# A change to a kernel

A Trainium2 kernel in Tile for eight cores. Each change is traced through the code before it is run; then its result is given, and at the end why.

## The inputs

From the reference program:

~~~python
D_MODEL = 2048
BATCH = 1
SEQ = 512
DEPTH = 1
HEAD_DIM = 128
MIX_W = D_MODEL
RET_HEADS = (MIX_W // 2) // HEAD_DIM
RET_W = RET_HEADS * HEAD_DIM
RET_CHUNK = 128
DSA_HEADS = (MIX_W // 2) // HEAD_DIM
DSA_KV_HEADS = 2
DSA_W = DSA_HEADS * HEAD_DIM
DSA_KV_W = DSA_KV_HEADS * HEAD_DIM
IDX_HEADS = 16
IDX_DIM = 64
TOPK_MAX = 256
Q_BLOCK = 128
D_FF = 4 * D_MODEL
N_MOD = 6
IN_SPLITS = (RET_W, RET_W, RET_W, RET_W,
             DSA_W, DSA_KV_W, DSA_KV_W,
             IDX_HEADS * IDX_DIM, IDX_DIM, IDX_HEADS)
IN_WIDTH = sum(IN_SPLITS)
EPS = 1e-6
kernel_name = "hybrid_retention_dsa_adaln_block"
_drawn_inputs = setup_float32
def setup_float32(seed: int = 0) -> dict:
    key = jax.random.key(0)
    ks = jax.random.split(key, 16)
    nrm = jax.random.normal
    f32 = jnp.float32
    return {
        "x": nrm(ks[0], (BATCH, SEQ, D_MODEL), f32),
        "c": nrm(ks[1], (BATCH, D_MODEL), f32),
        "w_ada": nrm(ks[2], (DEPTH, D_MODEL, N_MOD * D_MODEL), f32) * (0.5 * D_MODEL ** -0.5),
        "b_ada": nrm(ks[3], (DEPTH, N_MOD * D_MODEL), f32) * 0.01,
        "norm1_g": 1.0 + 0.02 * nrm(ks[4], (DEPTH, D_MODEL), f32),
        "norm2_g": 1.0 + 0.02 * nrm(ks[5], (DEPTH, D_MODEL), f32),
        "w_in": nrm(ks[6], (DEPTH, D_MODEL, IN_WIDTH), f32) * (D_MODEL ** -0.5),
        "ret_beta": 1.0 + 0.02 * nrm(ks[7], (DEPTH, RET_W), f32),
        "q_norm_g": 1.0 + 0.02 * nrm(ks[8], (DEPTH, HEAD_DIM), f32),
        "k_norm_g": 1.0 + 0.02 * nrm(ks[9], (DEPTH, HEAD_DIM), f32),
        "idx_k_norm_g": 1.0 + 0.02 * nrm(ks[10], (DEPTH, IDX_DIM), f32),
        "dsa_beta": 1.0 + 0.02 * nrm(ks[11], (DEPTH, DSA_W), f32),
        "w_out": nrm(ks[12], (DEPTH, MIX_W, D_MODEL), f32) * (MIX_W ** -0.5),
        "w_mlp1": nrm(ks[13], (DEPTH, D_MODEL, D_FF), f32) * (D_MODEL ** -0.5),
        "w_mlp2": nrm(ks[14], (DEPTH, D_FF, D_MODEL), f32) * (D_FF ** -0.5),
    }
def setup_float32(seed=0):
    import zlib
    import numpy as np
    out = dict(_drawn_inputs(seed))
    spreads = {}
    factors = {'b_ada': 3.281,
     'norm1_g': 8.0,
     'norm2_g': 21.226,
     'ret_beta': 36.558,
     'q_norm_g': 8.0,
     'k_norm_g': 8.0,
     'idx_k_norm_g': 8.0,
     'dsa_beta': 25.912}
    for name, (base, spread) in spreads.items():
        noise = np.random.default_rng([zlib.crc32(name.encode()), seed]).standard_normal(out[name].shape)
        drawn = base * np.exp(spread * noise) if base else spread * noise
        out[name] = __import__('jax').numpy.asarray(drawn.astype(out[name].dtype))
    for name, factor in factors.items():
        out[name] = (out[name] * factor).astype(out[name].dtype)
    return out
def setup_inputs():
    return {k: jnp.asarray(v).astype(jnp.bfloat16) for k, v in setup_float32(0).items()}
~~~

## The kernel

This version passes the check below. Parts that the changes do not touch are left out, as marked.

~~~python
import numpy as np
import ml_dtypes
from concourse import bass, mybir
BF = mybir.dt.bfloat16
F16 = mybir.dt.float16
F32 = mybir.dt.float32
OP = mybir.AluOpType
AF = mybir.ActivationFunctionType
AX = mybir.AxisListType
ENG = mybir.EngineType
EPS = 1e-6
NEG = -1e30
LOW = -3e38
A8 = ("core_a", "core_b", "hbm")
def input_shard_spec():
    return {
        "w_out": (None, None, A8),
        "w_mlp1": (None, None, A8),
        "w_mlp2": (None, None, A8),
    }
def _tables():
    f4, bf, f2 = np.float32, ml_dtypes.bfloat16, np.float16
# ... lines 23 to 74 left out
def kernel(tc, ins, outs):
# ... lines 76 to 93 left out
    ):
        def T(shape, dt, name, pool_=per):
            return pool_.tile(shape, dt, name=name)
        def acc(name="acc"):
            return psa.tile([128, 512], F32, name=name, tag="acc")
        def scp(name="scp", dt=F32):
            return pss.tile([128, 512], dt, name=name, tag="sc")
        def mps(name="mps", dt=F32):
            return psm.tile([128, 512], dt, name=name, tag="m")
        def view(base, off, shape, dt):
            n = int(np.prod(shape[1:])) * (2 if dt == F32 else 1)
            ap = base[:, off : off + n]
            ap = ap if dt == BF else ap.bitcast(dt)
            if len(shape) == 3:
                ap = ap.rearrange("p (a b) -> p a b", a=shape[1])
            return ap
        arena = T([128, 32768], BF, "arena")
        U = [T([128, 4096], BF, f"U{h}") for h in range(2)]
# ... lines 112 to 115 left out
        aAG = [[arena[:, o : o + 4096].rearrange("p (r f) -> p r f", r=8) for o in aoff[h]] for h in range(2)]
# ... lines 117 to 121 left out
        outAG = [[U[h][:, 2048 * t : 2048 * (t + 1)].rearrange("p (r f) -> p r f", r=8) for t in range(2)] for h in range(2)]
        sc1AG = T([128, 8, 2], F32, "sc1AG")
        sh1AG = T([128, 8, 2], F32, "sh1AG")
        sh2AG = T([128, 8, 2], F32, "sh2AG")
# ... lines 126 to 128 left out
        wi1t = [b1.tile([128, 3, 4, 128], BF, name=f"wi1_{q}", offset=3072 * q) for q in range(4)]
        wad = [b1.tile([128, 16, 256], BF, name=f"wad{i}", offset=12288 + 8192 * i) for i in range(2)]
        wi2 = [b2.tile([128, 16, 128], BF, name=f"wi2_{i}", offset=4096 * i) for i in range(4)]
        xg = b2.tile([128, 16, 512], BF, name="xg", offset=16384)
# ... lines 133 to 138 left out
        ) as cc:
            nsem = [0]
            def AG(out, in_, pat="R p f -> S p R f"):
                s = cc.sems[nsem[0]]
                nsem[0] += 1
                inc = cc.remote_dma_broadcast_einops(out, in_, remote_sem=s, repeat=pat)
                cc.wait_inc(s, inc, acquire=[out])
            def A2A(out, in_):
                s = cc.sems[nsem[0]]
                nsem[0] += 1
                inc = cc.remote_dma_broadcast_einops(out, in_, remote_sem=s, rearrange="R p S f -> S p R f")
                cc.wait_inc(s, inc, acquire=[out])
            def after(ins_, dep):
                tc.add_manual_dep(ins_.ins, dep.ins.name, mybir.DependencyInfo(mybir.DependencyClass.Sync, mybir.DependencyReason.DATA))
# ... lines 153 to 163 left out
            D = T([128, 512], F32, "D")
# ... lines 165 to 175 left out
            def load_ada(m, tile):
                return sp(out=tile[:], in_=wada[:, :, bass.ds(pid * 256 + m * 2048, 256)])
            def load_x(q):
                return sp(out=x[q], in_=xin[:, :, 512 * q : 512 * (q + 1)])
            def load_wi1(q):
                ks = slice(4 * q, 4 * q + 4)
                sp(out=wi1t[q][:, 0], in_=win[:, ks, bass.ds(pid * 128 + 5632, 128)])
                sp(out=wi1t[q][:, 1], in_=win[:, ks, bass.ds(soff, 128)])
                sp(out=wi1t[q][:, 2], in_=win[:, ks, bass.ds(pid * 128 + 4096, 128)])
            def load_wi2(i, kh):
                ks = slice(8 * kh, 8 * kh + 8)
                return sp(out=wi2[i][:, ks, :], in_=win[:, ks, bass.ds(pid * 128 + 1024 * i, 128)])
# ... lines 188 to 220 left out
            def warmup(n):
                ps = mps("warm")
                for _ in range(n):
                    pe.matmul(ps[:], warm[:, 0:128], warm, start=True, stop=True)
# ... lines 225 to 228 left out
            act.activation(ce[:], cf[:], AF.Exp, scale=-1.0)
            dve.tensor_scalar(ce[:], ce[:], 1.0, None, op0=OP.add)
            cr = T([128, 16], F32, "cr")
            dve.reciprocal(cr[:], ce[:])
            cs = T([128, 16], F32, "cs")
            dve.tensor_tensor(cs[:], cc_raw[:], cr[:], op=OP.mult)
            chl = T([128, 16, 2], BF, "chl")
            dve.tensor_copy(chl[:, :, 0], cs[:])
            dve.tensor_tensor(chl[:, :, 1], cs[:], chl[:, :, 0], op=OP.subtract)
            colps = mps("colps", BF)
            pe.transpose(colps[:, 0:16], rowsA[:], idb[0:16, 0:16])
# ... lines 240 to 242 left out
            dve.tensor_copy(cols[:], colps[:, 0:28])
            dve.tensor_copy(id32[:], idb)
            dve.tensor_scalar(idE[:], id32[:], EPS, None, op0=OP.mult)
            n1c = cols[:, 0:16]
            mods = T([128, 6, 2], F32, "mods")
            def ada(m, wt_):
                ps = mps("adaps")
                for j in range(2):
                    for k in range(16):
                        pe.matmul(ps[:, 2 * j : 2 * j + 2], wt_[:, k, 128 * j : 128 * (j + 1)], chl[:, k, :], start=k == 0, stop=k == 15)
                sb = rot.tile([128, 4], F32, name="adasb", tag="adasb")
                dve.tensor_copy(sb[:], ps[:, 0:4])
                for j in range(2):
                    r_ = dve.scalar_tensor_tensor(mods[:, m, j : j + 1], sb[:, 2 * j : 2 * j + 1], cols[:, 16 + 6 * j + m : 17 + 6 * j + m], sb[:, 2 * j + 1 : 2 * j + 2], op0=OP.add, op1=OP.add)
                return r_
            m1 = ada(1, wad[0])
            AG(sc1AG[:], mods[:, 1, :])
            after(load_x(1), m1)
            load_wi1(1)
# ... lines 262 to 280 left out
            gpf = T([128, 16], F32, "gpf")
            psG, p_iq, p_sl, p_dq = acc("psG"), acc("p_iq"), acc("p_sl"), acc("p_dq")
            def xt(q):
                for kk in range(4):
                    k = 4 * q + kk
                    ps = scp("xtp", BF)
                    for a in range(4):
                        pe.transpose(ps[:, 128 * a : 128 * (a + 1)], x[q][:, a, 128 * kk : 128 * (kk + 1)], idb)
                    if kk % 2 == 0:
                        dve.tensor_copy(xT[:, k, :], ps[:])
                    else:
                        act.copy(xT[:, k, :], ps[:])
            ssq = T([128, 4], F32, "ssq")
            x2d = arena[:, 0:4096].rearrange("p (q a d) -> p a q d", q=2, a=4)
            def squares(aa):
                for a in aa:
                    junk = view(arena, 20480, [128, 1024], BF).rearrange("p (q d) -> p q d", q=2)
                    act.activation(junk, x2d[:, a], AF.Square, accum_out=ssq[:, a : a + 1])
            def gram(q):
                for k in range(4 * q, 4 * q + 4):
                    for a in range(4):
                        xa = xT[:, k, 128 * a : 128 * (a + 1)]
                        pe.matmul(psG[:, 128 * a : 128 * (a + 1)], xa, xa, start=(k == 8 and a == 0), stop=(k == 15 and a == 3))
            wlo = [view(U[1], 2048 * c, [128, 16, 128], F16) for c in range(2)]
            wd = b1.tile([128, 16, 128], F16, name="wd", offset=28672)
            whp = view(arena, 28672, [128, 32, 128], F16)
            def prep(q):
                for k in range(4 * q, 4 * q + 4):
                    w = wi1t[q]
                    wh = whp[:, 2 * k : 2 * k + 2, :]
                    act.activation(wh, w[:, 0:2, k % 4, :], AF.Copy, scale=gp[:, k : k + 1])
                    for c in (1, 0):
                        dve.scalar_tensor_tensor(wlo[c][:, k, :], w[:, c, k % 4, :], (gp, gpf)[c][:, k : k + 1], wh[:, c, :], op0=OP.mult, op1=OP.subtract)
            def mm_sl(q):
                for k in range(4 * q, 4 * q + 4):
                    pe.matmul(p_sl[:], wlo[1][:, k, :], xT[:, k, :], start=k == 0, stop=k == 15)
            def mm_hi(q):
                for k in range(4 * q, 4 * q + 4):
                    pe.matmul(p_iq[:], whp[:, 2 * k, :], xT[:, k, :], start=k == 0, stop=False)
            def mm_lo(q):
                for k in range(4 * q, 4 * q + 4):
                    pe.matmul(p_iq[:], wlo[0][:, k, :], xT[:, k, :], start=False, stop=False)
            def mk_wd(q):
                for k in range(4 * q, 4 * q + 4):
                    dve.tensor_scalar(wd[:, k, :], wi1t[k // 4][:, 2, k % 4, :], gp[:, k : k + 1], None, op0=OP.mult)
            def mm_dq(q):
                for k in range(4 * q, 4 * q + 4):
                    pe.matmul(p_dq[:], wd[:, k, :], xT[:, k, :], start=k == 0, stop=False)
            def make_xg(q):
                for k in range(4 * q, 4 * q + 4):
                    dve.tensor_scalar(xg[:, k, :], xT[:, k, :], gp[:, k : k + 1], None, op0=OP.mult)
            dg0 = view(arena, 4096, [128, 4, 128], F32)
            dg = T([128, 4, 128], F32, "dg")
            ms = T([128, 4], F32, "ms")
            rms_b, rms2 = (view(U[0], 1024 * i, [128, 512], F32) for i in range(2))
            xt(0)
            dve.scalar_tensor_tensor(gp[:], sc1AG[:].rearrange("p r j -> p (r j)"), 1.0, n1c, op0=OP.add, op1=OP.mult)
            dve.tensor_scalar(gpf[:], gp[:], ff, None, op0=OP.mult)
            sh1 = T([128, 16, 2], BF, "sh1")
            sh1f = sh1AG[:].rearrange("p r j -> p (r j)")
# ... lines 341 to 343 left out
            def biases(lo, blocks):
                n = len(blocks)
                ps = mps("biasps")
                for i, w in enumerate(blocks):
                    for k in range(16):
                        pe.matmul(ps[:, 2 * i : 2 * i + 2], w(k), sh1[:, k, :], start=k == 0, stop=k == 15)
                sb = rot.tile([128, 8], F32, name="biassb", tag="biassb")
                dve.tensor_copy(sb[:, 0 : 2 * n], ps[:, 0 : 2 * n])
                sv = sb[:, 0 : 2 * n].rearrange("p (i two) -> p i two", two=2)
                dve.tensor_tensor(bias[:, lo : lo + n], sv[:, :, 0], sv[:, :, 1], op=OP.add)
            def w1col(c):
                return lambda k: wi1t[k // 4][:, c, k % 4, :]
            prep(0)
            warmup(8)
# ... lines 358 to 363 left out
            make_xg(0)
            m0 = ada(0, wad[1])
            AG(sh1AG[:], mods[:, 0, :])
            make_xg(1)
            mm_sl(1)
# ... lines 369 to 373 left out
            act.activation(onesA[:], ones32[:], AF.Copy, scale=A1)
            act.activation(idA2[:], id32[:], AF.Copy, scale=A2)
            xt(3)
            mm_hi(1)
# ... lines 378 to 382 left out
            for a in range(4):
                dve.scalar_tensor_tensor(dg0[:, a, :], psG[:, 128 * a : 128 * (a + 1)], ssq[:, a : a + 1], id32[:], op0=OP.add, op1=OP.mult)
            prep(3)
            biases(0, [w1col(c) for c in range(3)])
            dve.tensor_tensor(bias[:, 1:2], bias[:, 1:2], f1, op=OP.mult)
            for h in range(2):
                sl_ = slice(256 * h, 256 * (h + 1))
                pe.matmul(rmsps[:, sl_], ones32[:], dg0[:, 2 * h : 2 * h + 2, :].rearrange("p a d -> p (a d)"), start=True, stop=True)
            for h in range(2):
                sl_ = slice(256 * h, 256 * (h + 1))
                act.activation(rms_b[:, sl_], rmsps[:, sl_], AF.Ln, scale=1.0 / 2048, bias=epsc[:])
                act.activation(rms_b[:, sl_], rms_b[:, sl_], AF.Exp, scale=0.5)
                dve.tensor_scalar(rms2[:, sl_], rmsps[:, sl_], 1.0 / 2048, EPS, op0=OP.mult, op1=OP.add)
            mm_sl(3)
            mm_lo(1)
            pss_ = [scp("msq_s0"), scp("msq_s1")]
            p_qk = [None, None]
            def gen_qk():
                for i in range(2):
                    p_qk[i] = acc(f"p_qk{i}")
                    for k in range(16):
                        pe.matmul(p_qk[i][:], wi2[i][:, k, :], xg[:, k, :], start=k == 0, stop=False)
                        yield
            g_qk = gen_qk()
            def fill(g, n):
                for _ in range(n):
                    if next(g, "end") == "end":
                        return
# ... lines 411 to 413 left out
            def own(ap):
                return ap.rearrange("p (b s j) -> p b s j", b=2, s=8)
            def tmp(name, bufs=2):
                return rot.tile([128, 256], F32, name=name, tag=name, bufs=bufs)
            class H:
                pass
            P = [H(), H()]
            def half(h):
                return slice(256 * h, 256 * (h + 1))
            def slot1a(h):
                o = P[h]
                o.vs = tmp("vs")
                dve.scalar_tensor_tensor(o.vs[:], rms_b[:, half(h)], bias[:, 1:2], p_sl[:, half(h)], op0=OP.mult, op1=OP.add)
                o.sq = rot.tile([128, 2, 256], BF, name="sqb", tag="sq")[:, 0, :]
                act.activation(o.sq, o.vs[:], AF.Square)
            def slot1c(h):
                pe.matmul(pss_[h][:, 0:256], idA2[:], rms2[:, half(h)], start=True, stop=False)
            def slot1b(h):
                pe.matmul(pss_[h][:, 0:256], onesA[:], P[h].sq, start=False, stop=True)
            def rs_of(ps):
                m2 = tmp("m2")
                act.activation(m2[:], ps[:, 0:256], AF.Ln)
                act.activation(m2[:], m2[:], AF.Exp, scale=-0.5)
                return m2
            def slot2(h):
# ... lines 439 to 442 left out
                hi = rot.tile([128, 256], F16, name="hi", tag="hi", bufs=1)
                dve.tensor_copy(hi[:], sv[:])
                r_ = dve.scalar_tensor_tensor(slot_in[h], hi[:], f6, sv[:], op0=OP.mult, op1=OP.add)
                AG(slotAG[h], slot_in[h].bitcast(BF))
                return r_
            def add_bias(pp, c, i):
                dve.tensor_scalar(dg[:, i, :], id32[:], bias[:, c : c + 1], None, op0=OP.mult)
                pe.matmul(pp[:], dg[:, i, :], rms_b, start=False, stop=True)
            def add_bias16(pp, c, i):
                dve.tensor_scalar(dgb[:, i, :], idb, bias[:, c : c + 1], None, op0=OP.mult)
                pe.matmul(pp[:], dgb[:, i, :], rb16[:], start=False, stop=True)
            def dq1(h):
                o = P[h]
                sq = rot.tile([128, 2, 256], BF, name="sqb", tag="sq")[:, 0, :]
                act.activation(sq, p_dq[:, half(h)], AF.Square)
                o.psd = mps("msq_d")
                pe.matmul(o.psd[:, 0:256], idE[:], rms2[:, half(h)], start=True, stop=False)
                pe.matmul(o.psd[:, 0:256], onesD[:], sq, start=False, stop=True)
            def slot_copy(h):
                k16 = a2aI[h].bitcast(F16)
                act.copy(k16[:, :, 64:96].rearrange("p s (b j) -> p b s j", b=2), own(slot_in[h]))
            def iq_out(h):
                iv = a2aI[h][:, :, 0:32].rearrange("p s (b j) -> p b s j", b=2)
                r_ = act.copy(iv, own(p_iq[:, half(h)]))
                A2A(a2aO[h][:], a2aI[h])
                return r_
            def q_out(h):
                m2 = rs_of(P[h].psd)
                k16 = a2aQI.bitcast(F16)
                qv = k16[:, :, 32 * h : 32 * h + 32].rearrange("p s (b j) -> p b s j", b=2)
                for b in range(2):
                    ts = slice(256 * h + 128 * b, 256 * h + 128 * (b + 1))
                    r_ = dve.scalar_tensor_tensor(
                        qv[:, b], p_dq[:, ts].rearrange("p (s j) -> p s j", s=8), gqk[:], own(m2[:])[:, b], op0=OP.mult, op1=OP.mult)
                return r_
# ... lines 478 to 488 left out
            slot2(1)
            mm_lo(3)
            add_bias(p_iq, 0, 1)
            slot_copy(0)
            slot_copy(1)
            mk_wd(1)
            iq_out(0)
            last = iq_out(1)
            dve.tensor_copy(rb16[:], rms_b)
            mk_wd(2)
            mk_wd(3)
            colps = scp("colps2", BF)
            pe.transpose(colps[:, 0:14], rowsC[:], idb[0:14, 0:14])
            colC = T([128, 14], F32, "colC")
            dve.tensor_copy(colC[:], colps[:, 0:14])
            dsab = colC[:, 0:8]
            retb, qg, kg, idxg = (colC[:, i : i + 1] for i in (8, 9, 10, 11))
            gqk = T([128, 1], F32, "gqk")
            dve.scalar_tensor_tensor(gqk[:], qg, 128 ** -0.5, kg, op0=OP.mult, op1=OP.mult)
            make_xg(2)
            make_xg(3)
            xo = T([128, 2, 512], BF, "xo")
            sp(out=xo[:], in_=xT[:, bass.ds(pid * 2, 2), :])
            bulk = []
            def throttled(d, n=3):
                if len(bulk) >= n:
                    after(d, bulk[-n])
                bulk.append(d)
            def load_ada2(m, t_):
                for kh in range(2):
                    throttled(sp(out=t_[:, 8 * kh : 8 * kh + 8, :], in_=wada[:, 8 * kh : 8 * kh + 8, bass.ds(pid * 256 + m * 2048, 256)]))
            for i in range(1, 4):
                for kh in range(2):
                    d_ = load_wi2(i, kh)
                    if i == 1 and kh == 0:
                        after(d_, last)
                    throttled(d_)
            throttled(sp(out=tcs[:], in_=dcs[:, :]))
            throttled(sp(out=D[:], in_=dpd[bass.ds(pid, 1), :, :].rearrange("o p f -> p (o f)")))
            w1h = [None, None]
            w1in = ins["w_mlp1"][0].rearrange("(k p) c -> p k c", p=128)
            def load_w1(i):
                w1h[i] = b1.tile([128, 16, 512], BF, name=f"w1_{i}", offset=16384 * i)
                for kh in range(4):
                    throttled(sp(out=w1h[i][:, 4 * kh : 4 * kh + 4, :], in_=w1in[:, 4 * kh : 4 * kh + 4, 512 * i : 512 * (i + 1)]))
            def w1(k, f):
                return w1h[f // 4][:, k, 128 * (f % 4) : 128 * (f % 4 + 1)]
            ik = view(U[1], 0, [128, 512], F32)
            vg = [view(U[1], 1024 + 512 * g, [128, 4, 128], F16) for g in range(2)]
            iqq = [view(U[1], 2048 + 512 * h, [128, 256], F32).rearrange("p (b r j) -> p b r j", b=2, r=8) for h in range(2)]
            qq = [view(U[1], 3072 + 256 * h, [128, 256], F16).rearrange("p (b r j) -> p b r j", b=2, r=8) for h in range(2)]
            orig = [view(arena, 20480 + 512 * h, [128, 256], F32) for h in range(2)]
            wk = [view(arena, 21504 + 512 * h, [128, 256], F32) for h in range(2)]
            L = [view(arena, 22528 + 256 * h, [128, 128], F32) for h in range(2)]
            Z = [view(arena, 23040 + 256 * h, [128, 128], F32) for h in range(2)]
            pool.memset(orig[1][:, 192:256], LOW)
            def ik1(h):
                o = P[h]
                o.psk = mps("psk")
                for i, r in enumerate((4, 5, 6)):
                    pe.matmul(o.psk[:, 0:256], selik, slot16[h][:, r, :], start=i == 0, stop=i == 2)
                o.sq = tmp("sq")
                act.activation(o.sq[:], o.psk[:, 0:256], AF.Square)
            def ik2(h):
                o = P[h]
                ps = mps("ikms")
                pe.matmul(ps[:, 0:256], blk, o.sq[:], start=True, stop=True)
                o.rs = tmp("m2")
                act.activation(o.rs[:], ps[:, 0:256], AF.Ln, bias=epsc[:])
                act.activation(o.rs[:], o.rs[:], AF.Exp, scale=-0.5)
            def ik3(h):
                dve.scalar_tensor_tensor(ik[:, half(h)], P[h].psk[:, 0:256], idxg, P[h].rs[:], op0=OP.mult, op1=OP.mult)
            def hw1(h):
                iv = a2aO[h][:, :, 0:32].rearrange("p r (b j) -> p b r j", b=2)
                act.copy(iqq[h], iv)
                a16 = a2aO[h][:].bitcast(F16)
                psw = scp("psw")
                for e in range(2):
                    for i, r in enumerate((4, 5, 6)):
                        pe.matmul(psw[:, 32 * e : 32 * e + 32], aselh[e], a16[:, r, 64:96], start=i == 0, stop=i == 2)
                P[h].psw = psw
            def qq_copy():
                a16 = a2aQ[:].bitcast(F16)
                for h in range(2):
                    act.copy(qq[h], a16[:, :, 32 * h : 32 * h + 32].rearrange("p r (b j) -> p b r j", b=2))
            def hw2(h):
                dve.tensor_tensor(S32[h][:, :, 0:16], P[h].psw[:, 0:64].rearrange("p (a j) -> p a j", a=4), mask16.unsqueeze(1).to_broadcast([128, 4, 16]), op=OP.mult)
            def scores(b, name):
                h, bb, nk = b // 2, b % 2, 128 * (b + 1)
                r_ = []
                for e in range(2):
                    pr = slice(64 * e, 64 * e + 64)
                    psc = scp("psc")
                    pe.matmul(psc[:, 0:nk], iqq[h][pr, bb].rearrange("p r j -> p (r j)"), ik[pr, 0:nk], start=True, stop=True)
                    r = tmp("vs") if b == 1 else b2.tile([128, 512], F32, name=f"r{name}{e}", offset=4096 * (b % 2) + 2048 * e)
                    act.activation(r[:, 0:nk], psc[:, 0:nk], AF.Relu)
                    r_.append(r)
                return r_
            def wsum(b, r_, pscore, g0):
                h, bb = b // 2, b % 2
                w = 64 * (b + 1)
                for hf in range(2):
                    po = pscore[32 * (g0 + hf) : 32 * (g0 + hf) + 32, 0:w]
                    for e in range(2):
                        pe.matmul(po, S32[h][:, 2 * e + bb, :], r_[e][:, w * hf : w * (hf + 1)], start=e == 0, stop=(e == 1 and hf == 0))
                    if hf == 1:
                        pe.matmul(po[:, w - 128 : w], sel16, cbt[:], start=False, stop=True)
            def gen_sort(h):
                G, W = ((64, 128), (128, 256))[h]
                for r in range(16):
                    src = orig[h] if r == 0 else wk[h]
                    dve.max(L[h][0:G, 8 * r : 8 * r + 8], src[0:G, 0:W])
                    if r < 15:
# ... lines 602 to 608 left out
                dve.tensor_reduce(thr[0:G, :], Z[h][0:G, :], axis=AX.X, op=OP.min)
                dve.tensor_scalar(mb[h][0:G, 0:W], orig[h][0:G, 0:W], thr[0:G, :], NEG, op0=OP.is_lt, op1=OP.mult)
                yield
            ydin = [T([128, 8, 2, 16], BF, f"ydin{h}") for h in range(2)]
            def vtrans(h):
                for g in range(2):
                    ps = mps("vtp", F16)
                    for c in range(2):
                        pe.transpose(ps[:, 128 * c : 128 * (c + 1)], slot16[h][:, 2 + g, 128 * c : 128 * (c + 1)], id16)
                    act.copy(vg[g][:, 2 * h : 2 * h + 2, :], ps[:, 0:256].rearrange("p (c d) -> p c d", c=2))
            def gen_dsa(b):
                h, bb, nk = b // 2, b % 2, 128 * (b + 1)
                psl = scp("psl")
                for g in range(2):
                    q = qq[h][:, bb, 4 * g : 4 * g + 4, :].rearrange("p r j -> p (r j)")
                    for hh in range(h + 1):
                        lo, hi = 256 * hh, min(nk, 256 * (hh + 1))
                        pe.matmul(psl[64 * g : 64 * g + 64, lo:hi], q, slot16[hh][:, g, 0 : hi - lo], start=hh == 0, stop=False)
                if b == 0:
                    pe.matmul(psl[:, 0:128], rep[0], cbt[:], start=False, stop=True)
                else:
                    w = nk // 2
                    g0 = 2 if b == 3 else 0
                    for hf in range(2):
                        pe.matmul(psl[:, w * hf : w * (hf + 1)], rep[g0 + hf], mb[h][:, 0:w], start=False, stop=hf == 1)
                nmx = rot.tile([128, 1], F32, name="nmx", tag="nmx")
                dve.tensor_reduce(nmx[:], psl[:, 0:nk], axis=AX.X, op=OP.max, negate=True)
                p = view(arena, 23552 + 512 * (b % 2), [128, 512], F16)
                sm = rot.tile([128, 1], F32, name="sm", tag="sm")
                act.activation(p[:, 0:nk], psl[:, 0:nk], AF.Exp, bias=nmx[:], accum_out=sm[:])
                yield
                rs = rot.tile([128, 1], F32, name="rs", tag="rs")
                dve.reciprocal(rs[:], sm[:])
                dve.tensor_scalar(p[:, 0:nk], p[:, 0:nk], rs[:], None, op0=OP.mult)
                yield
                pst = mps("pst", F16)
                for c in range(b + 1):
                    pe.transpose(pst[:, 128 * c : 128 * (c + 1)], p[:, 128 * c : 128 * (c + 1)], id16)
                pT = rot.tile([128, 512], F16, name="pT", tag="pT")
                act.copy(pT[:, 0:nk], pst[:, 0:nk])
                yield
                pso = mps("pso")
                for g in range(2):
                    for c in range(b + 1):
                        pe.matmul(pso[:, 64 * g : 64 * g + 64], vg[g][:, c, :], pT[:, 128 * c + 64 * g : 128 * c + 64 * g + 64], start=c == 0, stop=c == b)
                dve.tensor_tensor(ydin[h][:, :, bb, :], pso[:, 0:128].rearrange("p (h j) -> p h j", h=8), dsab.unsqueeze(2).to_broadcast([128, 8, 16]), op=OP.mult)
                yield
            rot_qk = [view(arena, 3072 + 512 * i, [128, 512], BF) for i in range(2)]
            rv16 = [view(arena, 1024 + 512 * i, [128, 512], BF) for i in range(2)]
            def rotate1(i):
                pp = p_qk[i]
                add_bias16(pp, 3 + i, 1 + i)
                act.copy(rv16[i], pp[:])
            swb = [view(arena, 6656 + 512 * i, [128, 512], BF) for i in range(2)]
            def rotate2(i):
                ps = mps("swp")
                pe.matmul(ps[:], swapm, rv16[i], start=True, stop=True)
                act.copy(swb[i], ps[:])
            def rotate3(i):
                dve.tensor_tensor(rv16[i], rv16[i], cos, op=OP.mult)
                dve.tensor_tensor(swb[i], swb[i], sin, op=OP.mult)
                dve.tensor_tensor(rot_qk[i], rv16[i], swb[i], op=OP.add)
            rv = view(arena, 4096, [128, 4, 128], F16)
            sg = view(arena, 4608, [128, 4, 128], F32)
            sge = view(arena, 5632, [128, 512], F32)
            rstdc = T([128, 4], F32, "rstdc")
            def bias_vg():
                for i in range(2):
                    dve.tensor_scalar(dgb[:, 3 + i, :], idb, bias[:, 5 + i : 6 + i], None, op0=OP.mult)
            pvg = [None] * 4
            def gen_vg():
                for a in range(4):
                    pvg[a] = acc(f"pvg{a}")
                    for k in range(16):
                        for i in range(2):
                            pe.matmul(pvg[a][:, 128 * i : 128 * (i + 1)], xg[:, k, 128 * a : 128 * (a + 1)], wi2[2 + i][:, k, :], start=(k == 0 and i == 0), stop=False)
                        if k % 2 == 1:
                            yield
                    pe.matmul(pvg[a][:, 0:256], rb16[:, 128 * a : 128 * (a + 1)], dgb[:, 3:5, :].rearrange("p a d -> p (a d)"), start=False, stop=True)
            def vg_out(a):
                act.activation(rv[:, a, :], pvg[a][:, 0:128], AF.Copy, scale=rstdc[:, a : a + 1])
                act.activation(sg[:, a, :], pvg[a][:, 128:256], AF.Copy, scale=rstdc[:, a : a + 1])
            def gate(h, st):
                lo = 256 * h
                sgf = sg.rearrange("p a d -> p (a d)")[:, lo : lo + 256]
                e_ = sge[:, lo : lo + 256]
                if st == 0:
                    dve.tensor_scalar(e_, sgf, -80.0, None, op0=OP.max)
                    act.activation(e_, e_, AF.Exp, scale=-1.0)
                    act.activation(e_, e_, AF.Ln, bias=1.0)
                    act.activation(e_, e_, AF.Exp, scale=-1.0)
                else:
                    dve.tensor_tensor(sgf, sgf, e_, op=OP.mult)
            sS = [view(arena, 6656 + (0, 512, 896, 1152)[i], [128, 512 - 128 * i], BF) for i in range(4)]
            def ret_scores(i):
                N = 512 - 128 * i
                ps = scp("psS")
                pe.matmul(ps[:, 0:N], rot_qk[1][:, 128 * i : 128 * (i + 1)], rot_qk[0][:, 128 * i : 512], start=True, stop=True)
                dve.scalar_tensor_tensor(sS[i], ps[:, 0:N], rstdc[:, i : i + 1], D[:, 0:N], op0=OP.mult, op1=OP.mult)
            yrin = [T([128, 256], BF, f"yrin{h}") for h in range(2)]
            def gen_ret(j):
                pso = mps("pso_r")
                for i in range(j + 1):
                    pe.matmul(pso[:, 0:128], sS[i][:, 128 * (j - i) : 128 * (j - i + 1)], rv[:, i, :], start=i == 0, stop=i == j)
                st = rot.tile([128, 6], F32, name="st", tag="st")
                mv = rot.tile([128, 2], F32, name="mv", tag="mv")
                dve.bn_stats(st[:], pso[:, 0:128])
                dve.bn_aggr(mv[:], st[:])
                lr = rot.tile([128, 1], F32, name="lr", tag="lr")
                act.activation(lr[:], mv[:, 1:2], AF.Ln, bias=mse[:, j : j + 1])
                act.activation(lr[:], lr[:], AF.Exp, scale=-0.5)
                sgr = rot.tile([128, 128], F32, name="sgr", tag="sgr")
                act.activation(sgr[:], sg[:, j, :], AF.Copy, scale=lr[:])
                yield
                y = rot.tile([128, 128], BF, name="y", tag="y")
                dve.scalar_tensor_tensor(y[:], pso[:, 0:128], mv[:, 0:1], sgr[:], op0=OP.subtract, op1=OP.mult)
                yield
                pst = scp("pst_r", BF)
                pe.transpose(pst[:, 0:128], y[:], idb)
                act.activation(yrin[j // 2][:, 128 * (j % 2) : 128 * (j % 2 + 1)], pst[:, 0:128], AF.Copy, scale=retb)
                if j % 2 == 1:
                    AG(yrAG[j // 2], yrin[j // 2][:])
                yield
            x1 = T([128, 2, 512], BF, "x1")
            rstd2 = [T([128, 2], F32, f"rstd2{h}") for h in range(2)]
            rms2b = [T([128, 256], F32, f"rms2b{h}") for h in range(2)]
            pm = [None, None]
            def wout_part(h, first, last_, rhs, k0):
                if first:
                    pm[h] = acc("pm")
                for j in range(2):
                    for k in range(8):
                        pe.matmul(pm[h][:, 256 * j : 256 * (j + 1)], wout[:, k0 + k, 128 * j : 128 * (j + 1)], rhs[:, k], start=(first and j == 0 and k == 0), stop=(last_ and j == 1 and k == 7))
            def wout_a(h):
                wout_part(h, h == 1, h == 0, yrAG[h], 0)
            def wout_b(h):
                wout_part(h, h == 0, h == 1, ydAG[h].rearrange("p c (h b j) -> p h b c j", h=8, b=2), 8)
# ... lines 746 to 753 left out
            ik1(1)
            psA = acc("pscoreA")
            r1 = scores(1, "a")
            mm_dq(2)
            ik2(1)
            wsum(1, r1, psA, 0)
            act.copy(orig[0][0:64, 0:128], psA[0:64, 0:128])
            g_sA = gen_sort(0)
            hw1(1)
            mm_dq(3)
            add_bias16(p_dq, 2, 0)
            wad2 = arena[:, 8192:12288].rearrange("p (k c) -> p k c", k=16)
            wsc2 = b1.tile([128, 16, 256], BF, name="wsc2", offset=16384)
            wsh2 = b1.tile([128, 16, 256], BF, name="wsh2", offset=24576)
            load_ada2(2, wad2)
            wo_in = ins["w_out"][0].rearrange("(k p) c -> p k c", p=128)
            for kh in range(2):
                throttled(sp(out=wout[:, 8 * kh : 8 * kh + 8, :], in_=wo_in[:, 8 * kh : 8 * kh + 8, :]))
            w1in = ins["w_mlp1"][0].rearrange("(k p) c -> p k c", p=128)
            w2in = ins["w_mlp2"][0].rearrange("(k p) c -> p k c", p=128)
            load_ada2(4, wsc2)
            load_ada2(3, wsh2)
            dq1(0)
            dq1(1)
            fill(g_sA, 1)
            ik3(1)
            hw2(1)
            fill(g_sA, 5)
            q_out(0)
            q_out(1)
            A2A(a2aQ[:], a2aQI)
            dve.tensor_reduce(ms[:], dg0, axis=AX.X, op=OP.add)
            dve.tensor_scalar(ms[:], ms[:], 1.0 / 2048, EPS, op0=OP.mult, op1=OP.add)
            dve.tensor_scalar(mse[:], ms[:], EPS, None, op0=OP.mult)
            act.activation(rstdc[:], ms[:], AF.Ln)
            act.activation(rstdc[:], rstdc[:], AF.Exp, scale=-0.5)
            fill(g_qk, 99)
            fill(g_sA, 99)
            biases(3, [lambda k, i=i: wi2[i][:, k, :] for i in range(2)])
            vtrans(0)
            qq_copy()
            rotate1(0)
            rotate1(1)
            d0, d1 = gen_dsa(0), gen_dsa(1)
            fill(d0, 1)
            fill(d1, 1)
            biases(5, [lambda k, i=i: wi2[i][:, k, :] for i in (2, 3)])
            rotate2(0)
            rotate2(1)
            ada(2, wad2)
            wg2 = arena[:, 8192:12288].rearrange("p (k c) -> p k c", k=16)
            load_ada2(5, wg2)
            load_w1(0)
            bias_vg()
            g_vg = gen_vg()
            fill(g_vg, 3)
            fill(d0, 2)
            fill(d1, 2)
            vtrans(1)
            fill(g_vg, 6)
            rotate3(0)
            rotate3(1)
            vg_out(0)
            fill(d0, 1)
            fill(d1, 1)
            AG(ydAG[0], ydin[0][:].rearrange("p h b j -> p (h b j)"))
            fill(g_vg, 9)
            vg_out(1)
            gate(0, 0)
            ret_scores(0)
            ret_scores(1)
            rr = [gen_ret(j) for j in range(4)]
            r2 = scores(2, "b")
            gate(0, 1)
            fill(rr[0], 1)
            fill(rr[1], 1)
            wout_b(0)
            psB = acc("pscoreB")
            wsum(2, r2, psB, 0)
            fill(rr[0], 2)
            fill(rr[1], 2)
            act.copy(orig[1][0:64, 0:192], psB[0:64, 0:192])
            r3 = scores(3, "c")
            ada(4, wsc2)
            ada(3, wsh2)
            AG(sh2AG[:], mods[:, 3, :])
            load_w1(1)
            wsum(3, r3, psB, 2)
            act.copy(orig[1][64:128, :], psB[64:128, 0:256])
            ada(5, wg2)
            gate1 = mods[:, 2, :]
            g2s = T([128, 2], F32, "g2s")
            dve.scalar_tensor_tensor(g2s[:], mods[:, 4, :], 1.0, colC[:, 12:14], op0=OP.add, op1=OP.mult)
            g_sB = gen_sort(1)
            w2c = [None] * 4
            def load_w2():
                for i in range(4):
                    w2c[i] = b2.tile([128, 16, 256], BF, name=f"w2_{i}", offset=8192 * i)
                    for kh in range(2):
                        throttled(sp(out=w2c[i][:, 8 * kh : 8 * kh + 8, :], in_=w2in[:, 16 * i + 8 * kh : 16 * i + 8 * kh + 8, :]))
            def w2(k):
                return w2c[k // 16][:, k % 16, :]
            def resid(h):
                hs = half(h)
                u = rot.tile([128, 2, 256], BF, name="u", tag="vs")
                sq = rot.tile([128, 2, 256], BF, name="sqx", tag="sq")
                for j in range(2):
                    dve.scalar_tensor_tensor(x1[:, j, hs], pm[h][:, 256 * j : 256 * (j + 1)], gate1[:, j : j + 1], xo[:, j, hs], op0=OP.mult, op1=OP.add)
                    act.activation(sq[:, j, :], x1[:, j, hs], AF.Square)
                    dve.tensor_scalar(u[:, j, :], x1[:, j, hs], g2s[:, j : j + 1], None, op0=OP.mult)
                AG(uAG[h], u[:].rearrange("p j t -> p (j t)"))
                ps = mps("ssqp")
                for t in range(2):
                    for j in range(2):
                        pe.matmul(ps[:, t : t + 1], sq[:, j, 128 * t : 128 * (t + 1)], onesb[:], start=j == 0, stop=j == 1)
                si = T([128, 2], F32, f"ssqi{h}")
                dve.tensor_copy(si[:], ps[:, 0:2])
                AG(ssqAG[h][:], si[:])
            def norm_x1(h):
                m = T([128, 2], F32, f"m{h}")
                dve.tensor_reduce(m[:], ssqAG[h][:].rearrange("p r t -> p t r"), axis=AX.X, op=OP.add)
                dve.tensor_scalar(m[:], m[:], 1.0 / 2048, EPS, op0=OP.mult, op1=OP.add)
                dve.reciprocal(rstd2[h][:], m[:])
                ln = T([128, 2], F32, f"ln{h}")
                act.activation(ln[:], m[:], AF.Ln)
                act.activation(ln[:], ln[:], AF.Exp, scale=0.5)
                ps = scp("rms2p")
                for t in range(2):
                    dve.tensor_scalar(dg[:, 2 * h + t, :], id32[:], ln[:, t : t + 1], None, op0=OP.mult)
                    pe.matmul(ps[:, 128 * t : 128 * (t + 1)], ones32[:], dg[:, 2 * h + t, :], start=True, stop=True)
                act.copy(rms2b[h][:], ps[:, 0:256])
            x1t = T([128, 4, 256], BF, "x1t")
            def x1_tok(h):
                for t in range(2 * h, 2 * h + 2):
                    ps = scp("x1tp", BF)
                    for j in range(2):
                        pe.transpose(ps[:, 128 * j : 128 * (j + 1)], x1[:, j, 128 * t : 128 * (t + 1)], idb)
                    act.copy(x1t[:, t, :], ps[:, 0:256])
            b2c = T([128, 8], F32, "b2c")
            def mlp1_mm(h, f):
                pz = acc("pz")
                for k in range(16):
                    pe.matmul(pz[:, 0:256], w1(k, f), uAG[h][:, k // 2, 256 * (k % 2) : 256 * (k % 2 + 1)], start=k == 0, stop=k == 15)
                return pz
            def mlp1_out(h, f, pz, ain):
                zz = rot.tile([128, 256], F32, name="zz", tag="m2")
                dve.scalar_tensor_tensor(zz[:], rms2b[h][:], b2c[:, f : f + 1], pz[:, 0:256], op0=OP.mult, op1=OP.add)
                dve.scalar_tensor_tensor(ain[:, f % 2, :], zz[:], 0.0, zz[:], op0=OP.max, op1=OP.mult)
                if f % 2 == 1:
                    AG(aAG[h][f // 2], ain[:].rearrange("p i t -> p (i t)"))
            def mlp1_half(h, hook):
                for f in range(8):
                    if f % 2 == 0:
                        ain = rot.tile([128, 2, 256], BF, name="ain", tag="ain", bufs=3)
                    pz = mlp1_mm(h, f)
                    hook(f, 0)
                    mlp1_out(h, f, pz, ain)
                    hook(f, 1)
            g2b = T([128, 256], F32, "g2b")
            def gen_mlp2(h, t):
                py = acc("py")
                for c in range(4):
                    for r in range(8):
                        for i in range(2):
                            pe.matmul(py[:, 0:256], aAG[h][c][:, r, 256 * i + 128 * t : 256 * i + 128 * (t + 1)], w2(8 * r + 2 * c + i), start=(c, r, i) == (0, 0, 0), stop=(c, r, i) == (3, 7, 1))
                        if r % 4 == 3:
                            yield
                o1 = rot.tile([128, 256], F32, name="o1", tag="m2")
                dve.scalar_tensor_tensor(o1[:], py[:, 0:256], rstd2[h][:, t : t + 1], g2b[:], op0=OP.mult, op1=OP.mult)
                ob = rot.tile([128, 256], BF, name="ob", tag="ob")
                dve.tensor_tensor(ob[:], o1[:], x1t[:, 2 * h + t, :], op=OP.add)
                AG(outAG[h][t], ob[:])
                r0 = 256 * h + 128 * t
                nc.sync.dma_start(out=outs[0][0, r0 : r0 + 128, :].rearrange("p (r f) -> p r f", r=8), in_=outAG[h][t])
            fill(g_sB, 1)
            wout_a(0)
            fill(g_sB, 2)
            resid(0)
            sh2 = T([128, 16], BF, "sh2")
            dve.tensor_copy(sh2[:], sh2AG[:].rearrange("p r j -> p (r j)"))
            def b2_half(lo):
                ps = mps("psb2")
                for f in range(4):
                    for k in range(16):
                        pe.matmul(ps[:, f : f + 1], w1(k, lo + f), sh2[:, k : k + 1], start=k == 0, stop=k == 15)
                dve.tensor_copy(b2c[:, lo : lo + 4], ps[:, 0:4])
            fill(g_vg, 99)
            vg_out(2)
            vg_out(3)
            gate(1, 0)
            b2_half(0)
            for i in range(2, 4):
                ret_scores(i)
            gate(1, 1)
            fill(g_sB, 2)
            fill(rr[2], 1)
            fill(rr[3], 1)
            d2, d3 = gen_dsa(2), gen_dsa(3)
            def hookA(f, st):
                if st == 0:
                    if f == 0:
                        norm_x1(0)
                    elif f == 1:
                        fill(rr[2], 1)
                        fill(rr[3], 1)
                    elif f == 2:
                        fill(rr[2], 1)
                        fill(rr[3], 1)
                        load_w2()
                    elif f == 3:
                        b2_half(4)
                    elif f == 4:
                        wout_a(1)
                    elif f == 5:
                        x1_tok(0)
                    elif f == 6:
                        psg = mps("psg")
                        for i in range(2):
                            dve.tensor_scalar(dg[:, i, :], id32[:], mods[:, 5, i : i + 1], None, op0=OP.mult)
                            pe.matmul(psg[:, 128 * i : 128 * (i + 1)], ones32[:], dg[:, i, :], start=True, stop=True)
                        act.copy(g2b[:], psg[:, 0:256])
                else:
                    fill(g_sB, 2)
            mlp1_half(0, hookA)
            g20 = gen_mlp2(0, 0)
            fill(g_sB, 99)
            fill(g20, 1)
            fill(d2, 1)
            fill(d3, 1)
            fill(g20, 2)
            fill(d2, 1)
            fill(d3, 1)
            fill(g20, 1)
            fill(d2, 1)
            fill(d3, 1)
            fill(g20, 1)
            fill(d2, 1)
            fill(d3, 1)
            AG(ydAG[1], ydin[1][:].rearrange("p h b j -> p (h b j)"))
            fill(g20, 99)
            g21 = gen_mlp2(0, 1)
            fill(g21, 3)
            wout_b(1)
            fill(g21, 1)
            resid(1)
            fill(g21, 3)
            x1_tok(1)
            fill(g21, 99)
            def hookB(f, st):
                if f == 0 and st == 0:
                    norm_x1(1)
            mlp1_half(1, hookB)
            for t in range(2):
                fill(gen_mlp2(1, t), 99)
~~~

## The check

Each version is built for the chip and then run in the instruction-level simulator with its race detector on. The run must end, and the outputs must be finite and agree with the reference within bounds. A version can fail by a data race, a semaphore race, a deadlock, NaN or inf, wrong values, a read of memory that it has not written, or a refusal by the build. The simulator fills memory that was never written with NaN and refuses most reads of bytes that still belong to an earlier tile. Tile gives a tile its slot at its first write; tiles of one tag take their slots in the order in which the code first writes them, while other ready work may be reordered; a deadlock over slots is found when the kernel is built.

## Change 1, to the kernel above

~~~diff
--- before.py
+++ after.py
@@ -510,7 +510,9 @@
             xo = T([128, 2, 512], BF, "xo")
             sp(out=xo[:], in_=xT[:, bass.ds(pid * 2, 2), :])
             bulk = []
-            def throttled(d, n=3):
+            lag = [3]
+            def throttled(d, n=None):
+                n = n or lag[0]
                 if len(bulk) >= n:
                     after(d, bulk[-n])
                 bulk.append(d)
@@ -788,30 +790,35 @@
             act.activation(rstdc[:], ms[:], AF.Ln)
             act.activation(rstdc[:], rstdc[:], AF.Exp, scale=-0.5)
             fill(g_qk, 99)
-            fill(g_sA, 99)
+            fill(g_sA, 7)
             biases(3, [lambda k, i=i: wi2[i][:, k, :] for i in range(2)])
+            rotate1(0)
+            rotate1(1)
+            fill(g_sA, 1)
             vtrans(0)
             qq_copy()
-            rotate1(0)
-            rotate1(1)
-            d0, d1 = gen_dsa(0), gen_dsa(1)
-            fill(d0, 1)
-            fill(d1, 1)
             biases(5, [lambda k, i=i: wi2[i][:, k, :] for i in (2, 3)])
+            fill(g_sA, 1)
             rotate2(0)
             rotate2(1)
+            d0, d1 = gen_dsa(0), gen_dsa(1)
             ada(2, wad2)
             wg2 = arena[:, 8192:12288].rearrange("p (k c) -> p k c", k=16)
             load_ada2(5, wg2)
+            lag[0] = 2
             load_w1(0)
+            fill(g_sA, 99)
             bias_vg()
             g_vg = gen_vg()
             fill(g_vg, 3)
+            fill(d0, 1)
+            fill(d1, 1)
+            fill(g_vg, 2)
+            rotate3(0)
             fill(d0, 2)
             fill(d1, 2)
             vtrans(1)
-            fill(g_vg, 6)
-            rotate3(0)
+            fill(g_vg, 4)
             rotate3(1)
             vg_out(0)
             fill(d0, 1)
@@ -823,24 +830,22 @@
             ret_scores(0)
             ret_scores(1)
             rr = [gen_ret(j) for j in range(4)]
-            r2 = scores(2, "b")
+            ada(4, wsc2)
             gate(0, 1)
+            ada(3, wsh2)
             fill(rr[0], 1)
             fill(rr[1], 1)
+            AG(sh2AG[:], mods[:, 3, :])
+            load_w1(1)
             wout_b(0)
+            r2 = scores(2, "b")
             psB = acc("pscoreB")
             wsum(2, r2, psB, 0)
             fill(rr[0], 2)
             fill(rr[1], 2)
             act.copy(orig[1][0:64, 0:192], psB[0:64, 0:192])
+            ada(5, wg2)
             r3 = scores(3, "c")
-            ada(4, wsc2)
-            ada(3, wsh2)
-            AG(sh2AG[:], mods[:, 3, :])
-            load_w1(1)
-            wsum(3, r3, psB, 2)
-            act.copy(orig[1][64:128, :], psB[64:128, 0:256])
-            ada(5, wg2)
             gate1 = mods[:, 2, :]
             g2s = T([128, 2], F32, "g2s")
             dve.scalar_tensor_tensor(g2s[:], mods[:, 4, :], 1.0, colC[:, 12:14], op0=OP.add, op1=OP.mult)
@@ -869,17 +874,20 @@
                 si = T([128, 2], F32, f"ssqi{h}")
                 dve.tensor_copy(si[:], ps[:, 0:2])
                 AG(ssqAG[h][:], si[:])
-            def norm_x1(h):
+            ln2 = [T([128, 2], F32, f"ln{h}") for h in range(2)]
+            def norm_a(h):
                 m = T([128, 2], F32, f"m{h}")
                 dve.tensor_reduce(m[:], ssqAG[h][:].rearrange("p r t -> p t r"), axis=AX.X, op=OP.add)
                 dve.tensor_scalar(m[:], m[:], 1.0 / 2048, EPS, op0=OP.mult, op1=OP.add)
-                dve.reciprocal(rstd2[h][:], m[:])
-                ln = T([128, 2], F32, f"ln{h}")
+                ln = ln2[h]
                 act.activation(ln[:], m[:], AF.Ln)
                 act.activation(ln[:], ln[:], AF.Exp, scale=0.5)
+                dve.reciprocal(rstd2[h][:], m[:])
+                for t in range(2):
+                    dve.tensor_scalar(dg[:, 2 * h + t, :], id32[:], ln[:, t : t + 1], None, op0=OP.mult)
+            def norm_b(h):
                 ps = scp("rms2p")
                 for t in range(2):
-                    dve.tensor_scalar(dg[:, 2 * h + t, :], id32[:], ln[:, t : t + 1], None, op0=OP.mult)
                     pe.matmul(ps[:, 128 * t : 128 * (t + 1)], ones32[:], dg[:, 2 * h + t, :], start=True, stop=True)
                 act.copy(rms2b[h][:], ps[:, 0:256])
             x1t = T([128, 4, 256], BF, "x1t")
@@ -902,14 +910,42 @@
                 if f % 2 == 1:
                     AG(aAG[h][f // 2], ain[:].rearrange("p i t -> p (i t)"))
             def mlp1_half(h, hook):
+                pz, ain = [None] * 8, [None] * 4
+                def out(f):
+                    if f % 2 == 0:
+                        ain[f // 2] = rot.tile([128, 2, 256], BF, name="ain", tag="ain", bufs=3)
+                    mlp1_out(h, f, pz[f], ain[f // 2])
+                    hook(f, 1)
                 for f in range(8):
-                    if f % 2 == 0:
-                        ain = rot.tile([128, 2, 256], BF, name="ain", tag="ain", bufs=3)
-                    pz = mlp1_mm(h, f)
-                    hook(f, 0)
-                    mlp1_out(h, f, pz, ain)
-                    hook(f, 1)
+                    pz[f] = mlp1_mm(h, f)
+                    if f == 0:
+                        norm_a(h)
+                    elif f == 1:
+                        norm_b(h)
+                        hook(0, 0)
+                        out(0)
+                    if f > 0:
+                        hook(f, 0)
+                        out(f)
             g2b = T([128, 256], F32, "g2b")
+            def mlp2_last():
+                h, t = 1, 1
+                r0 = 256 * h + 128 * t
+                og = U[0][:, 0:2048].rearrange("p (n r f) -> p n r f", n=2, r=8)
+                ov = outs[0][0, r0 : r0 + 128, :].rearrange("p (r n f) -> p n r f", r=8, n=2)
+                for n in range(2):
+                    cs = slice(128 * n, 128 * (n + 1))
+                    py = acc("py")
+                    for c in range(4):
+                        for r in range(8):
+                            for i in range(2):
+                                pe.matmul(py[:, 0:128], aAG[h][c][:, r, 256 * i + 128 * t : 256 * i + 128 * (t + 1)], w2(8 * r + 2 * c + i)[:, cs], start=(c, r, i) == (0, 0, 0), stop=(c, r, i) == (3, 7, 1))
+                    o1 = rot.tile([128, 128], F32, name="o1", tag="sgr")
+                    dve.scalar_tensor_tensor(o1[:], py[:, 0:128], rstd2[h][:, t : t + 1], g2b[:, cs], op0=OP.mult, op1=OP.mult)
+                    ob = rot.tile([128, 128], BF, name="ob", tag="y")
+                    dve.tensor_tensor(ob[:], o1[:], x1t[:, 2 * h + t, cs], op=OP.add)
+                    AG(og[:, n], ob[:])
+                    nc.sync.dma_start(out=ov[:, n], in_=og[:, n])
             def gen_mlp2(h, t):
                 py = acc("py")
                 for c in range(4):
@@ -925,10 +961,11 @@
                 AG(outAG[h][t], ob[:])
                 r0 = 256 * h + 128 * t
                 nc.sync.dma_start(out=outs[0][0, r0 : r0 + 128, :].rearrange("p (r f) -> p r f", r=8), in_=outAG[h][t])
-            fill(g_sB, 1)
             wout_a(0)
+            wsum(3, r3, psB, 2)
+            act.copy(orig[1][64:128, :], psB[64:128, 0:256])
+            resid(0)
             fill(g_sB, 2)
-            resid(0)
             sh2 = T([128, 16], BF, "sh2")
             dve.tensor_copy(sh2[:], sh2AG[:].rearrange("p r j -> p (r j)"))
             def b2_half(lo):
@@ -946,13 +983,12 @@
                 ret_scores(i)
             gate(1, 1)
             fill(g_sB, 2)
-            fill(rr[2], 1)
-            fill(rr[3], 1)
             d2, d3 = gen_dsa(2), gen_dsa(3)
             def hookA(f, st):
                 if st == 0:
                     if f == 0:
-                        norm_x1(0)
+                        fill(rr[2], 1)
+                        fill(rr[3], 1)
                     elif f == 1:
                         fill(rr[2], 1)
                         fill(rr[3], 1)
@@ -999,9 +1035,6 @@
             fill(g21, 3)
             x1_tok(1)
             fill(g21, 99)
-            def hookB(f, st):
-                if f == 0 and st == 0:
-                    norm_x1(1)
-            mlp1_half(1, hookB)
-            for t in range(2):
-                fill(gen_mlp2(1, t), 99)
+            mlp1_half(1, lambda f, st: None)
+            fill(gen_mlp2(1, 0), 99)
+            mlp2_last()
~~~

### Trace

1. The diff, hunk by hunk.
 - `throttled` takes its distance from `lag[0]`, which is 3 and then 2 from `load_w1(0)` on.
 - `g_sA` fills become 7, 1, 1, 99. `rotate1` moves ahead of `vtrans(0)`. `d0`/`d1` start after `fill(g_sA, 99)`, between `g_vg` fills of 3, 2 and 4.
 - `ada(4)`, `ada(3)`, the sh2 AG and `load_w1(1)` move ahead of `wout_b(0)`. `r2` moves after it. `ada(5)` precedes `r3`. `wsum(3)` and its copy move after `wout_a(0)`.
 - `norm_x1` splits into `norm_a` (DVE, ACT, `dg`) and `norm_b` (tag "sc", `rms2b`), with `ln2` named at top level.
 - `mlp1_half` runs one tile ahead ("acc" `pz`).
 - `mlp2_last` is new: "acc" `py` twice, tags "sgr" and "y", `og` in `U[0]`, two AGs, two output DMAs.
 - `rr[2]`, `rr[3]` first fills move into hook 0. `fill(g_sB, 1)` and `hookB` go.

2. Throttle. With n=2, `after(d, bulk[-2])` names a DMA already traced, so every edge points backwards. `n = n or lag[0]` reads 3 for earlier calls, as before. No cycle comes from these edges.

3. Does `d1` read `mb[0]` before the sort writes it? `gen_dsa(1)` reads `mb[h][:, 0:w]` in its first part. `fill(g_sA, 99)` runs to the generator's end, whose last printed writer is `dve.tensor_scalar(mb[h]...`, and `fill(d1, 1)` comes afterwards. The number of yields inside `gen_sort` is partly left out, but 99 covers 16 rounds at the printed granularity. `rotate1` needs `bias[:, 3:5]`, given by `biases(3, ...)` one line up. `bias_vg` needs 5 and 6, from `biases(5, ...)`, still earlier.

4. Counts. `gen_dsa` has four yields; `d0` gets 1+2+1 = 4, so `ydin[0]` is written before `AG(ydAG[0], ...)`. `gen_vg` yields eight times per `a`: 3+2+4 = 9, so the ninth resume issues the closing bias matmul of `pvg[0]`, and `vg_out(0)` follows. After nine more, 18 yields: the 17th resume closed `pvg[1]` before `vg_out(1)`, and `pvg[2]` is open. These totals equal the old 3+6 and 9. `rotate3(0)` reads `rv16[0]` and `swb[0]`, both written by `rotate1` and `rotate2` above.

5. Can "acc" run out? At `wout_b(0)`, `pvg[2]` is open and `pm[0]` opens; `psB` then makes three. Formerly `psB` ended before `wout_a(0)`; now it lasts until `act.copy(orig[1][64:128, :], psB[64:128, 0:256])`. `pvg[3]` first writes in `fill(g_vg, 99)`, after that copy and after `resid(0)`. The initial `psG, p_iq, p_sl` are held together, so at least three slots exist. Three live ones fit.

6. PSUM flags in `psB`. `wsum(2)` writes partitions 0:64 and `wsum(3)` 64:128. The Trainium skill's PSUM page says a first matmul clears bits in one bank over the quadrants written, so the delayed `start` cannot disturb the first half. Within a 32-row group, `hf=0` ends before `hf=1` starts, as formerly.

7. Does `r3` survive its wait? Its tiles sit in b2 at bytes 4096..8192, over `wi2_1`, whose readers `gen_qk` and `biases(3)` are past. `r2` sits at 0..4096. `w2_0` covers 0..8192, but `load_w2()` runs at hook f=2, after `wsum(3)`. Nothing else is allocated there in between.

8. `load_w1(1)` takes b1 bytes 16384..32768, over `wsc2` and `wsh2`. Their readers `ada(4)` and `ada(3)` are traced before it, and its slot waits on them. Those readers need loads issued earlier on SP, so the queue does not block its own supply. `wg2` is loaded before `load_w1(0)`, and `ada(5, wg2)` reads it later. `g2s` reads `mods[:, 4, :]`, written earlier now.

9. Tag "m" around `rr`. `ada(4)` and `ada(3)` release their "m" tiles through `dve.tensor_copy(sb[:], ...)` before `fill(rr[0], 1)`. Two `pso_r` tiles then stay open; the lines to `fill(rr[0], 2)` use "acc" and "sc" only. `ada(5)` comes after that release. For `rr[2]`/`rr[3]`, hook 0 opens both, then `g_sB` fills and a `pz`, then hook 1 writes `y` and releases. No new "m" tile intervenes. Three fills reach the third yield at f=2, so `yrAG[1]` is sent before `wout_a(1)` at f=4.

10. `gen_sort(1)` reads all of `orig[1]`. The fill before `wout_a(0)` is gone, and the first fill now follows both copies; columns 192:256 of rows 0:64 come from the `pool.memset`. `fill(g_sB, 99)` still precedes `d2`.

11. `mlp1_half`, h=0. f=0: `pz[0]`, `norm_a`. f=1: `pz[1]`, `norm_b`, hook 0, `out(0)`, hook 1, `out(1)`. f=2: `pz[2]`, hook 2, `out(2)`. f=4: hook 4 opens `pm[1]` beside `pz[4]`. f=7: `out(7)` sends `aAG[h][3]`. At most two accumulators plus `pm[1]` are open. `rms2b` is written by `norm_b` before `out(0)`; `b2c[:, 4:8]` by hook 3 before `out(4)`. `dg[:, 0:2]` is read by `norm_b` before hook 6 rewrites it. Even f allocates `ain[f // 2]` and odd f fills its other half. Formerly `rstd2` was computed first; its order against `ln` is free, since both read `m`.

12. `mlp2_last` shapes. `og[:, n]` is [128, 8, 128], with core stride 128 elements and n stride 1024, 2048 in all. `ob` is [128, 128], matching "R p f -> S p R f". Output column = 256r + 128n + f, where core r holds its 256 columns and `cs` picks half n of `w2`, `g2b` and `x1t`. Values and placement agree. The "sgr" and "y" tiles have the shapes and types `gen_ret` gave those tags.

13. May a peer overwrite `U[0][:, 0:2048]` while this core still stores from it? `outAG[0][0]` lived there and its `nc.sync.dma_start` reads it; `rms_b` and `rms2` are long dead. The AG names `og[:, n]` as `out`, a tracked view of `U[0]`, and ends in `cc.wait_inc(s, inc, acquire=[out])`. The receiver's readiness after earlier accesses is the collective builder's task, and that code is not printed. Both halves are disjoint, each with its own semaphore, so no increment can satisfy the other's wait.

14. Semaphore supply. Calls before: 25 AG (sc1, sh1, two slot, two yr, sh2, two yd, two u, two ssq, eight a, four out) and 3 A2A, 28. Now 29. The size of `cc.sems` is in left-out lines, so index 28 cannot be confirmed from the page. The printed lines give no contradiction.

15. Forecast. No printed line yields a failure. The riskiest new access is the remote write into `U[0][:, 0:2048]`, closed as far as printed by the tracked `out` and `acquire=[out]`. What doubt remains lies in the twenty-ninth semaphore and the unseen handshake. The version should pass.

Verdict before the run: it passes the check (chance of passing: 83 in 100).

### Result

The version failed with a data race.

~~~text
concourse.bass_interp.WorkerRaceCondition: Worker process crashed during simulation: 1 (exit code 1), 3 (exit code 1), 5 (exit code 1), 7 (exit code 1)
Worker 1 raised bass_rust.RaceCondition: Multi-core race on U0_116: prior op issued by core 0, current op issued by core 4 (detected on core 0)
WRITE(U0_116) without proper synchronization with prior op READ(U0_116) that updates DMAHW7_88 to 144, but this WRITE only waited on DMAHW7_88 >= 128. The prior op is SDMA packets on HWDGE queue of SP (qSPDynamicHW) engines 0,1,2,3,4,5,6,7,8,9,10,11,12,13,14,15 (#68 on engine 0).
Prior Instruction I-2117 :  SP DMACopy wait:S[PE_88]>=1062 out=[dt.bfloat16@out_set:[[2048, 128], [1, 2048]]] in=[dt.bfloat16@U0_116_set:[[4096, 128], [1, 2048]]] queue=qSPDynamicHW mode=Copy oob_is_err=True cce_op=AluOpType.bypass single_packet=False ant_dge_precooked=True  update:S[DMAHW7_88]+=16 layer=timed_kernel
Current Instruction I-2558 :  PL RemoteDMABroadcastHostgenTriggerAnt wait:S[DVE_88]>=327 out=[dt.bfloat16@U0_116_set:[[4096, 128], [1, 1024]]] in=[dt.bfloat16@ob_2556_set:[[128, 128], [1, 128]]] contiguous_bytes=256 remote_sem=128 remote_sem_name=collective_27_88 local_sem_update=SyncUpdate(sync_type='semaphore', id=133, ant_name='DMAHOSTGEN0_88', update_mode='sem-add-imm', update_value=16, update_reg=None) src_stride_d=0 src_stride_i=262144 src_stride_j=0 dst_stride_s=256 dst_stride_i=262144 dst_stride_j=0 dim_i=128 dim_j=1 dst_shared=False cce=0 cce_dtype=0 replica_group_size=8 port_peer_onl [cut]
Prior Instruction Traceback:
File "kernel.py", line 1029, in kernel
fill(g20, 99)
File "kernel.py", line 409, in fill
if next(g, "end") == "end":
File "kernel.py", line 963, in gen_mlp2
nc.sync.dma_start(out=outs[0][0, r0 : r0 + 128, :].rearrange("p (r f) -> p r f", r=8), in_=outAG[h][t])
~~~

## Trying a fix

The prior operation is core 0's SP store I-2117, issued by `fill(g20, 99)`: it reads `outAG[0][0]`, `U[0][:, 0:2048]`, and raises `DMAHW7_88` to 144. The current one is core 4's send I-2558 in `mlp2_last`, writing 1024 elements per partition of core 0's `U0_116`. Its history covers only 128, so that store may still be reading. `acquire=[out]` orders only a core's own later accesses, and nothing printed after the store tells core 4, before its push, that the store is done. The line that set it off is `og = U[0][:, 0:2048]...`. The target must have no such unawaited reader. `outAG[0][1]` has one, and so does `outAG[1][0]`. `U[1][:, 2048:4096]`, formerly `outAG[1][1]`, fits: its printed readers of `iqq` and `qq` end before their results feed `ydAG[1]`.

~~~diff
--- before.py
+++ after.py
@@ -932,5 +932,5 @@
                 h, t = 1, 1
                 r0 = 256 * h + 128 * t
-                og = U[0][:, 0:2048].rearrange("p (n r f) -> p n r f", n=2, r=8)
+                og = U[1][:, 2048:4096].rearrange("p (n r f) -> p n r f", n=2, r=8)
                 ov = outs[0][0, r0 : r0 + 128, :].rearrange("p (r n f) -> p n r f", r=8, n=2)
                 for n in range(2):
~~~

The two halves of `og` fill exactly the 2048 elements that `outAG[1][1]` used in the passing kernel, disjoint from `outAG[1][0]`. Earlier readers there feed `ydAG[1]`, whose data every core needs before `mlp2_last`. Shape, strides and semaphore count stay the same. The race appeared at the first of the last two sends, so the second send, the final stores and the values are still unproved; their arithmetic traces correctly, and that risk is small. Chance of passing: 93 in 100.

The patched version passed the check.

The run confirms that moving `og` cures the fault, adding no order and giving up nothing; the patched version was not run on a chip. The cause says "writing 1024 elements per partition", but that is the span of `out`: `contiguous_bytes=256` gives core 4 only 128 of them. Not all earlier readers feed `ydAG[1]`: those of `iqq[0]` and `qq[0]` feed `ydAG[0]`, and `mm_sl` reads `wlo[1]` in the same bytes for `p_sl`, which `slot1a` reads. The left-out lines may hold further views of `U[1]`; that none of them has an unordered reader there rests on the passing run. No other printed place needs mending.

## Why change 1 failed

A push needs the receiver's earlier reads of the target ordered before it at every sender. This follows from the message and a settled fact: `acquire=` holds only the receiver's own later accesses. Before the change, each `outAG[h][t]` received one output broadcast and one store.

On a chip only the checker objects, as far as the print shows: core 4's push follows `mlp1_half(1, ...)` and `gen_mlp2(1, 0)`, long after that store was issued, and no corruption was shown (not run).

The trace in hindsight. Step 13 asked the right question and then closed it wrongly. It quoted `cc.wait_inc(s, inc, acquire=[out])` and left the rest as "the collective builder's task", while step 15 called the access "closed as far as printed". The assumption was that tracking `out` locally also restrains the remote senders. In the printed `AG`, the count is announced after the send and concerns data arriving. A list of the readers of `U[0][:, 0:2048]`, carried on past `rms_b` and `rms2` to the store, would have asked what tells a peer that the store is done.

Step 13's disjoint halves and separate semaphores are beside the point, since the conflict is with the old store. Step 14's totals of 28 and 29 recount correctly; the patched version also makes 29 calls and passes, so that doubt falls away.

Three smaller statements are false but harmless. Step 6 speaks of `hf=0` and `hf=1` within one 32-row group, while `pscore[32 * (g0 + hf) : ...]` gives each its own group. Step 9 puts a `pz` between hook 0 and hook 1, while `pz[1]` is issued before hook 0, as step 11 lists. Step 1 says that `mlp1_half` runs one tile ahead, while only `pz[1]` is issued ahead of `out(0)`; from f=2 on each `pz[f]` is followed by its own `out(f)`.

To carry over. When a change pushes a collective into a buffer that the receiver has read earlier, by an output DMA for instance, find what orders the end of that read before each sender's push. A receiver-side `acquire=[out]` does not.
